# A change to a kernel

A Trainium2 kernel in Tile. Each change is traced through the code before it is run; then its result is given, and at the end why.

## The inputs

From the reference program:

~~~python
D_MODEL = 1024
BATCH = 1
SEQ = 1024
DEPTH = 1
GRID_W = 64
D_MIX = D_MODEL
D_CONV = D_MIX // 2
D_ATTN = D_MIX - D_CONV
HEAD_DIM = 64
N_HEADS = D_ATTN // HEAD_DIM
CONV_WIDTH = 31
NA_ROWS = 8
NA_COLS = 16
D_FF = -(-8 * D_MODEL // (3 * 256)) * 256
D_IN = 2 * D_CONV + 3 * D_ATTN
EPS = 1e-6
kernel_name = "hybrid_conformer_conv_neighbourhood_attn_block"
_drawn_inputs = setup_inputs
def setup_inputs(seed: int = 0) -> dict:
    key = jax.random.key(seed)
    ks = jax.random.split(key, 16)
    f32 = jnp.float32
    n = lambda k, shape, s: (jax.random.normal(k, shape, f32) * s).astype(f32)
    return {
        "x": n(ks[0], (BATCH, SEQ, D_MODEL), 1.0),
        "norm1_g": 1.0 + n(ks[1], (DEPTH, D_MODEL), 0.02),
        "w_in": n(ks[2], (DEPTH, D_MODEL, D_IN), D_MODEL ** -0.5),
        "q_norm_g": 1.0 + n(ks[3], (DEPTH, HEAD_DIM), 0.02),
        "k_norm_g": 1.0 + n(ks[4], (DEPTH, HEAD_DIM), 0.02),
        "rpb": n(ks[5], (DEPTH, N_HEADS, 2 * NA_ROWS - 1, 2 * NA_COLS - 1), 0.1),
        "dw_kernel": n(ks[6], (DEPTH, CONV_WIDTH, D_CONV), CONV_WIDTH ** -0.5),
        "dw_bias": n(ks[7], (DEPTH, D_CONV), 0.02),
        "conv_ln_g": 1.0 + n(ks[8], (DEPTH, D_CONV), 0.02),
        "conv_ln_b": n(ks[9], (DEPTH, D_CONV), 0.02),
        "w_out": n(ks[10], (DEPTH, D_MIX, D_MODEL), D_MIX ** -0.5),
        "norm2_g": 1.0 + n(ks[11], (DEPTH, D_MODEL), 0.02),
        "w_gate": n(ks[12], (DEPTH, D_MODEL, D_FF), D_MODEL ** -0.5),
        "w_up": n(ks[13], (DEPTH, D_MODEL, D_FF), D_MODEL ** -0.5),
        "w_down": n(ks[14], (DEPTH, D_FF, D_MODEL), D_FF ** -0.5),
    }
def setup_inputs(seed=0):
    import zlib
    import numpy as np
    out = dict(_drawn_inputs(seed))
    spreads = {}
    factors = {'norm1_g': 5.151,
     'q_norm_g': 8.0,
     'k_norm_g': 8.0,
     'rpb': 5.783,
     'dw_bias': 11.391,
     'conv_ln_g': 19.796,
     'conv_ln_b': 19.197,
     'norm2_g': 4.093}
    for name, (base, spread) in spreads.items():
        noise = np.random.default_rng([zlib.crc32(name.encode()), seed]).standard_normal(out[name].shape)
        drawn = base * np.exp(spread * noise) if base else spread * noise
        out[name] = __import__('jax').numpy.asarray(drawn.astype(out[name].dtype))
    for name, factor in factors.items():
        out[name] = (out[name] * factor).astype(out[name].dtype)
    return out
~~~

## The kernel

This version passes the check below.

~~~python
import numpy as np
import concourse.bass as bass
import concourse.tile as tile
from concourse import bacc, bass_utils, mybir
F32 = mybir.dt.float32
F32R = mybir.dt.float32r
AF = mybir.ActivationFunctionType
OP = mybir.AluOpType
PSUM = bass.MemoryType.PSUM
P = 128
D = 1024
S = 1024
KB = D // P
DC = 512
NH = 8
HD = 64
CW = 31
FF = 2816
FB = FF // P
EPS = 1e-6
NEG = -1e30
GW = 64
AR = 12
SIDE = (16, 17, 18, 19, 20, 21, 22)
WIN = ((0, 24, 8), (8, 32, 0), (24, 32, 0), (40, 24, 0))
def layout(v):
    f = {k: np.asarray(a)[0] for k, a in v.items()}
    w_in = f["w_in"]
    ag = w_in[:, :2 * DC].reshape(KB, P, 8, P).transpose(2, 1, 0, 3)
    qkv = w_in[:, 2 * DC:].reshape(4, 2, P, 3, 512).transpose(3, 0, 2, 1, 4)
    gu = np.stack([f["w_gate"], f["w_up"]]).reshape(2, KB, P, FB, P).transpose(3, 0, 2, 1, 4)
    wd = f["w_down"].reshape(FB, P, D)
    par = np.concatenate([
        f["norm1_g"].reshape(KB, P).T,
        f["dw_kernel"].reshape(CW, 4, P).transpose(2, 1, 0).reshape(P, 4 * CW),
        f["dw_bias"].reshape(4, P).T,
        f["conv_ln_g"].reshape(4, P).T,
        f["conv_ln_b"].reshape(4, P).T,
        np.concatenate([f["q_norm_g"]] * 2)[:, None],
        np.concatenate([f["k_norm_g"]] * 2)[:, None],
    ], axis=1)
    out = {
        "x": f["x"],
        "xt": f["x"].T.reshape(4, 2, P, 2, 512).transpose(3, 0, 2, 1, 4),
        "ag": ag.reshape(8, P, KB * P),
        "qkv": qkv.reshape(3, 4, P, 1024),
        "wo": f["w_out"],
        "gu": gu.reshape(FB, 2, P, KB * P),
        "wd": wd,
        "g2": f["norm2_g"][None],
        "rpb": f["rpb"],
        "par": par,
    }
    return {k: np.ascontiguousarray(a) for k, a in out.items()}
def body(tc, a):
    from contextlib import ExitStack
    with ExitStack() as ctx:
        build(ctx, tc, a)
def build(ctx, tc, a):
    nc = tc.nc
    pe, act, dve, pool = nc.tensor, nc.scalar, nc.vector, nc.gpsimd
    sb = ctx.enter_context(tc.tile_pool(name="sb", bufs=1))
    ps = ctx.enter_context(tc.tile_pool(name="ps", bufs=1, space=PSUM))
    ctx.enter_context(tc.manual_schedule())
    dr = ctx.enter_context(tc.tile_pool(name="dr", bufs=1, space=bass.MemoryType.DRAM))
    def T(tag, shape, bufs, name, dt=F32):
        return sb.tile(shape, dt, tag=tag, bufs=bufs, name=name)
    def G(name, dt=F32):
        return T("G", [P, 1024], 22, name, dt)
    def R(name):
        return T("R", [P, 1024], 3, name)
    def H(name, dt=F32):
        return T("H", [P, 4096], 6, name, dt)
    def ST(name, dt=F32):
        return T("st", [P, 512], 5, name, dt)
    def PT(name):
        return T("pt", [P, 512], 6, name)
    def SM(name, n=8):
        return T("sm", [P, 8], 16, name)[:, :n]
    def mm(name):
        return ps.tile([P, 512], F32, tag="mm", bufs=4, name=name)
    def tp(name):
        return ps.tile([P, 512], F32, tag="tp", bufs=2, name=name)
    def cv(name):
        return ps.tile([P, 1024], F32, tag="cv", bufs=1, name=name)
    def split(hi, lo, src, sub=(pool,)):
        act.copy(hi, src)
        n = src.shape[-1] // len(sub)
        for i, eng in enumerate(sub):
            sl = slice(i * n, (i + 1) * n)
            eng.tensor_tensor(*[w[..., sl] for w in (lo, src, hi.bitcast(F32))], OP.subtract)
    def mac(acc, l, r, start, stop):
        (lh, ll), (rh, rl) = l, r
        pe.matmul(acc, lh, rh, start=start, stop=False, skip_group_check=True)
        pe.matmul(acc, lh, rl, start=False, stop=False, skip_group_check=True)
        pe.matmul(acc, ll, rh, start=False, stop=stop, skip_group_check=True)
    woven = []
    def weave():
        if woven:
            woven.pop(0)()
    def unravel():
        while woven:
            weave()
    chunks, raws = [], {}
    pos = [0, 0]
    def want(src, name, dst, sub=(pool,)):
        chunks.append((src, name, dst, sub))
    def issue():
        if pos[0] < len(chunks):
            src, name, _, _ = chunks[pos[0]]
            if pos[0] not in raws:
                raws[pos[0]] = R(name + "r")
            d = raws[pos[0]]
            if len(src.shape) == 3:
                d = d.rearrange("p (k m) -> p k m", k=src.shape[1])
            for q in (0, 1) if name == "wk0" else (None,):
                sl = slice(None) if q is None else slice(q * 512, q * 512 + 512)
                (nc.scalar if q == 0 else nc.sync).dma_start(d[:, sl], src[:, sl])
            pos[0] += 1
    def take(n=1, ahead=True):
        for _ in range(n):
            i = pos[1]
            while pos[0] <= i:
                issue()
            _, _, dst, sub = chunks[i]
            hi, lo = dst()
            split(hi, lo, raws.pop(i), sub)
            pos[1] += 1
            if ahead and pos[0] < i + 4:
                issue()
    def take_parts(jobs, n=4, sub=pool):
        i = pos[1]
        hi, lo = chunks[i][2]()
        w = 1024 // n
        def part(o):
            sl = slice(o, o + w)
            split(hi[:, sl], lo[:, sl], raws[i][:, sl], (sub,))
            if o + w == 1024:
                raws.pop(i)
                issue()
        pos[1] += 1
        jobs.extend(lambda o=o: part(o) for o in range(0, 1024, w))
    def g_pair(name, into):
        def dst():
            hl = (G(name + "h", F32R), G(name + "l", F32R))
            into.append(hl)
            return hl
        return dst
    wn = {n: [] for n in range(3)}
    wag = {(i, c): [] for i in range(2) for c in range(4)}
    for k2 in range(4):
        want(a["qkv"][1, k2], f"wk{k2}", g_pair(f"wk{k2}", wn[1]), (dve, pool))
    for c in range(4):
        for i in (1, 0):
            want(a["ag"][4 * i + c], f"ag{i}{c}", g_pair(f"ag{i}{c}", wag[i, c]))
    for n in (0, 2):
        for k2 in range(4):
            want(a["qkv"][n, k2], f"w{n}{k2}", g_pair(f"w{n}{k2}", wn[n]))
    wo, woq = {}, {}
    def wo_dst(d, k0):
        def dst():
            if (d, k0 // 4) not in woq:
                woq[d, k0 // 4] = H(f"wo{d}{k0}", F32R)
            q = woq[d, k0 // 4]
            o = k0 % 4 * 1024
            hl = (q[:, o:o + 1024], q[:, o + 1024:o + 2048])
            for j in range(2):
                wo[d, k0 + j] = [w[:, j * 512:(j + 1) * 512] for w in hl]
            return hl
        return dst
    for d in range(2):
        for k0 in (4, 6, 0, 2):
            want(a["wo"][k0 * P:(k0 + 2) * P, d * 512:(d + 1) * 512].rearrange("(k p) m -> p k m", p=P),
                 f"wo{d}{k0}", wo_dst(d, k0), (pool,) * 4 if d == 0 and k0 < 4 else (pool,))
    hT = [[H(f"hT{h}{w}", F32R).rearrange("p (k s) -> p k s", s=512) for w in range(2)] for h in range(2)]
    x_t, xr = {}, {}
    FIRST, SECOND, ALL = slice(0, 256), slice(256, 512), slice(0, 512)
    def load_x(t):
        x_t[t] = G(f"x{t}")
        nc.sync.dma_start(x_t[t], a["x"][t * P:(t + 1) * P, :])
    def load_xt(h, kp, sl):
        if (h, kp) not in xr:
            xr[h, kp] = G(f"xt{h}{kp}").rearrange("p (k s) -> p k s", s=512)
        for ks in (slice(0, 1), slice(1, 2)) if (h, kp, sl) == (0, 0, FIRST) else (slice(0, 2),):
            nc.sync.dma_start(xr[h, kp][:, ks, sl], a["xt"][h, kp][:, ks, sl])
    xr[0, 0] = G("xt00").rearrange("p (k s) -> p k s", s=512)
    raws[0] = R("wk0r")
    ones = ST("ones")[:, :P]
    ident = T("ident", [P, P], 1, "ident")
    par = T("par", [P, 146], 1, "par")
    for kp in range(4):
        load_xt(0, kp, FIRST)
        if kp < 3:
            issue()
        if kp == 0:
            nc.scalar.dma_start(par, a["par"])
        load_xt(0, kp, SECOND)
    g1 = par[:, 0:8]
    dwk = par[:, 8:132].rearrange("p (c t) -> p c t", t=CW)
    dwb, lng, lnb = par[:, 132:136], par[:, 136:140], par[:, 140:144]
    qg, kg = par[:, 144:145], par[:, 145:146]
    eps = T("eps", [P, 1], 1, "eps")
    dve.memset(eps, EPS)
    warm = SM("warm", 1)
    act.activation(warm, eps, AF.Sqrt)
    pool.memset(ones, 1.0)
    run_up = tp("up")
    for _ in range(11):
        pe.matmul(run_up[:, :P], ones, ones, start=True, stop=True)
    pool.affine_select(ident, ones, pattern=[[-1, P]], compare_op=OP.is_equal, fill=0.0,
                       base=0, channel_multiplier=1)
    qgs = T("qgs", [P, 1], 1, "qgs")
    dve.tensor_scalar(qgs, qg, HD ** -0.5, None, op0=OP.mult)
    t1 = [dr.tile([NH, 16, 15, ncol], F32, name=f"t1{ty}") for ty, ncol in enumerate((24, 32, 24))]
    tf = {(rh, ty): dr.tile([8, 16, NH, AR * t1[ty].shape[-1]], F32, name=f"tf{rh}{ty}")
          for rh in range(2) for ty in range(3)}
    def rstd_of(ss, scale, name):
        n = ss.shape[-1]
        sd = SM(name + "d", n)
        act.activation(sd, ss, AF.Sqrt, bias=eps, scale=scale)
        r = SM(name + "r", n)
        dve.reciprocal(r, sd)
        return r
    r1 = T("r1", [P, 8], 1, "r1")
    def h_split(h, k, sl):
        src = xr[h, k // 2][:, k % 2, sl]
        hi, lo = [w[:, k, sl] for w in hT[h]]
        act.activation(hi, src, AF.Copy, scale=g1[:, k:k + 1])
        dve.scalar_tensor_tensor(lo, src, g1[:, k:k + 1], hi.bitcast(F32), OP.mult, OP.subtract)
    def bn_sum(t, ss=None):
        st, mv = T("bn", [P, 2, 6], 2, f"sb{t}"), SM(f"sv{t}", 2)
        ss = SM(f"s1{t}", 1) if ss is None else ss
        for i in range(2):
            dve.bn_stats(st[:, i], x_t[t][:, i * 512:(i + 1) * 512])
        dve.bn_aggr(mv, st)
        dve.scalar_tensor_tensor(ss, mv[:, 0:1], mv[:, 0:1], mv[:, 1:2], OP.mult, OP.add)
        return ss, 1.0
    def sq_sum(t):
        ss = SM(f"s1{t}", 1)
        act.activation(cv(f"j{t}"), x_t[t], AF.Square, accum_out=ss)
        return ss, 1.0 / D
    def stats1(t):
        ss, scale = (bn_sum if t % 2 else sq_sum)(t)
        sd = SM(f"sd1{t}", 1)
        act.activation(sd, ss, AF.Sqrt, bias=eps, scale=scale)
        dve.reciprocal(r1[:, t:t + 1], sd)
    rb = []
    def r_rows(h):
        if not rb:
            rb.append(G("rb"))
        pt = tp(f"rb{h}")
        for i in range(4):
            pe.transpose(pt[:, i * P:(i + 1) * P], r1[:, 4 * h + i:4 * h + i + 1].to_broadcast([P, P]), ident)
        dve.tensor_copy(rb[0][:, h * 512:(h + 1) * 512], pt)
    def nat(n, t):
        z = mm(f"z{n}{t}")
        h, o = divmod(t * P, 512)
        for k in range(KB):
            mac(z, [q[:, k, o:o + P] for q in hT[h]],
                [q[:, (k % 2) * 512:(k % 2) * 512 + 512] for q in wn[n][k // 2]], k == 0, k == KB - 1)
            weave()
        return z
    u = []
    def span(t):
        lo, hi = max(0, 15 - t), min(S, S + 15 - t)
        return slice(lo, hi), slice(lo + t - 15, hi + t - 15)
    def conv_taps():
        for c in range(4):
            while len(u) <= c or not u[c][1]:
                yield False
            uc = u[c][0]
            acc = cv(f"cv{c}")
            dve.tensor_scalar(acc, uc, dwk[:, c, 15:16], dwb[:, c:c + 1], op0=OP.mult, op1=OP.add)
            yield True
            for t in range(CW):
                if t != 15 and t not in SIDE:
                    o, i = span(t)
                    dve.scalar_tensor_tensor(acc[:, o], uc[:, i], dwk[:, c, t:t + 1], acc[:, o], OP.mult, OP.add)
                    yield True
            for _ in range(2 * len(SIDE)):
                if len(aside) <= c or not aside[c][1]:
                    side()
            dve.tensor_tensor(uc, acc, aside[c][0], OP.add)
            yield True
    aside = []
    def side_taps():
        for c in range(4):
            while len(u) <= c or not u[c][1]:
                yield
            uc = u[c][0]
            pa = G(f"pa{c}")
            aside.append([pa, False])
            for n, t in enumerate(SIDE):
                o, i = span(t)
                if n == 0:
                    pool.memset(pa[:, S - 1:], 0.0)
                    act.activation(pa[:, o], uc[:, i], AF.Copy, scale=dwk[:, c, t:t + 1])
                else:
                    pr = G(f"pr{c}{t}")
                    act.activation(pr[:, o], uc[:, i], AF.Copy, scale=dwk[:, c, t:t + 1])
                    pool.tensor_tensor(pa[:, o], pa[:, o], pr[:, o], OP.add)
                aside[c][1] = n == len(SIDE) - 1
                yield
    sides = side_taps()
    def side():
        next(sides, None)
    conv = conv_taps()
    def pump(n):
        for _ in range(n):
            if not next(conv, False):
                return
    qT, kT = H("qT").rearrange("p (c s) -> p c s", s=S), H("kT").rearrange("p (c s) -> p c s", s=S)
    def head_sq(n, t, z):
        sq, ss = ST(f"sq{n}{t}"), SM(f"s{n}{t}")
        r = r1[:, t:t + 1]
        if n == 1 and t < 4:
            act.activation(sq, z, AF.Square, scale=r)
            dve.tensor_reduce(ss, sq.rearrange("p (h d) -> p h d", d=HD), mybir.AxisListType.X, OP.add)
        else:
            for h in range(NH):
                act.activation(sq[:, h * HD:(h + 1) * HD], z[:, h * HD:(h + 1) * HD], AF.Square, scale=r,
                               accum_out=ss[:, h:h + 1])
        sd = SM(f"d{n}{t}")
        act.activation(sd, ss, AF.Sqrt, bias=eps, scale=1.0 / HD)
        return sd
    def head_scale(n, t, z, sd):
        r = SM(f"r{n}{t}")
        dve.reciprocal(r, sd)
        zn = ST(f"zn{n}{t}")
        dve.scalar_tensor_tensor(zn.rearrange("p (h d) -> p h d", d=HD), z.rearrange("p (h d) -> p h d", d=HD),
                                 r1[:, t:t + 1], r[:, :, None].to_broadcast([P, NH, HD]), OP.mult, OP.mult)
        return zn
    def head_T(n, t, zn):
        pt = tp(f"zt{n}{t}")
        for c in range(4):
            pe.transpose(pt[:, c * P:(c + 1) * P], zn[:, c * P:(c + 1) * P], ident)
        if n == 0:
            q5 = qT.rearrange("p c (h b i j) -> p c h b i j", h=2, b=4, j=16)
            p5 = pt.rearrange("p (c i b j) -> p c i b j", c=4, i=2, j=16)
            for i in range(2):
                act.activation(q5[:, :, t // 4, :, 2 * (t % 4) + i, :], p5[:, :, i], AF.Copy, scale=qgs)
        else:
            act.activation(kT[:, :, t * P:(t + 1) * P], pt.rearrange("p (c s) -> p c s", s=P), AF.Copy, scale=kg)
    vd = dr.tile([S, 512], F32, name="vd")
    def value_out(t, z):
        vs = ST(f"vs{t}")
        act.activation(vs, z, AF.Copy, scale=r1[:, t:t + 1])
        nc.scalar.dma_start(vd[t * P:(t + 1) * P, :], vs)
    pend = []
    def step(post=None, n_taps=4):
        todo = pend[:]
        pend.clear()
        if post is not None:
            pend.append(post)
        behind()
        for f in todo:
            f(n_taps)
        if not todo:
            pump(n_taps)
        side()
    def head_post(n, t, z, lag=7):
        def f(n_taps):
            sd = head_sq(n, t, z)
            pump(2 + {(1, 5): 3, (0, 1): 2}.get((n, t), 0))
            zn = head_scale(n, t, z, sd)
            pump(1)
            woven.extend([lambda: None] * lag)
            woven.append(lambda: head_T(n, t, zn))
        return f
    def glu_step(c, h, part, accs, extra=None):
        acc = accs[part] = mm(f"gl{c}{h}{part}")
        w = [q.rearrange("p (k m) -> p k m", m=P) for q in wag[1 - part, c][0]]
        for k in range(KB):
            mac(acc, [q[:, k, :] for q in w], [q[:, k, :] for q in hT[h]], k == 0, k == KB - 1)
            weave()
        if extra:
            extra(0)
        def gate(n_taps):
            sg = accs["sg"] = ST(f"sg{c}{h}")
            row = rb[0][:, h * 512:(h + 1) * 512]
            dve.tensor_tensor(sg, acc, row, OP.mult)
            act.activation(sg, sg, AF.Sigmoid)
            pump(2 if (c, h) == (1, 0) else 1)
            dve.tensor_tensor(sg, sg, row, OP.mult)
            pump(n_taps - 2)
        def val(n_taps):
            if h == 0:
                u.append([G(f"u{c}"), False])
            dve.tensor_tensor(u[c][0][:, h * 512:(h + 1) * 512], acc, accs["sg"], OP.mult)
            u[c][1] = h == 1
            pump(3)
        step((gate, val)[part])
    aside_dma = []
    def bias_tables():
        neg = G("neg")
        pool.memset(neg, NEG)
        def fill1(ty):
            n = 15 * t1[ty].shape[-1]
            nc.sync.dma_start(t1[ty].rearrange("h j u b -> (h j) (u b)"), neg[:, :n])
        def fill2(rh, ty):
            n = 3 * AR * t1[ty].shape[-1] if ty != 1 else 2 * AR * 32
            for o in range(0, NH * AR * t1[ty].shape[-1], n):
                w = min(n, NH * AR * t1[ty].shape[-1] - o)
                nc.sync.dma_start(tf[rh, ty].rearrange("i j h c -> (i j) (h c)")[:, o:o + w], neg[:, :w])
        def run(ty, j):
            b0, shift = ((max(j - 8, 0), 15), (j, 7), (min(j, 8), 7))[ty]
            o = b0 - j + shift
            nc.sync.dma_start(t1[ty][:, j, :, b0:b0 + 16], a["rpb"][:, :, o:o + 16])
        def rows_of(rh, ty, i):
            ncol = t1[ty].shape[-1]
            a0 = max(i - 4, 0) if rh == 0 else min(i, 4)
            u0 = a0 - i + (7 if rh == 0 else 3)
            nc.sync.dma_start(tf[rh, ty][i, :, :, a0 * ncol:(a0 + 8) * ncol],
                              t1[ty][:, :, u0:u0 + 8, :].rearrange("h j u b -> j h (u b)"))
        for ty in (0, 2, 1):
            fill1(ty)
        for ty in (0, 2, 1):
            aside_dma.extend(lambda ty=ty, j=j: run(ty, j) for j in range(16))
            for rh in range(2):
                aside_dma.append(lambda rh=rh, ty=ty: fill2(rh, ty))
        for ty in (0, 2, 1):
            for rh in range(2):
                aside_dma.extend(lambda rh=rh, ty=ty, i=i: rows_of(rh, ty, i) for i in range(8))
    def behind(n=6):
        for _ in range(n):
            if aside_dma:
                aside_dma.pop(0)()
    def project(n, t, post):
        z = nat(n, t)
        step(post(n, t, z))
    zs = [mm(f"z1{t}") for t in range(4)]
    def four(kp, js, ts):
        for j, t in ((j, t) for j in js for t in ts):
            k = 2 * kp + j
            mac(zs[t], [q[:, k, t * P:(t + 1) * P] for q in hT[0]],
                [q[:, j * 512:(j + 1) * 512] for q in wn[1][kp]], k == 0, k == KB - 1)
    for kp in range(4):
        parts = []
        take_parts(parts, 2, dve)
        for j in range(2):
            h_split(0, 2 * kp + j, FIRST)
            parts[j]()
        for j in range(2):
            h_split(0, 2 * kp + j, SECOND)
        if kp == 1:
            for t in range(4):
                load_x(t)
        if kp < 3:
            four(kp, (0, 1), (0, 1))
            four(kp, (0, 1), (2, 3))
    take(1, False)
    for t in range(4):
        stats1(t)
    for t in range(4):
        four(3, (0, 1), (t,))
        if t < 3:
            head_post(1, t, zs[t], 2)(4)
    pend.append(head_post(1, 3, zs[3], 2))
    for q in range(4):
        load_xt(1, q, ALL)
    for t in range(4, 8):
        load_x(t)
    take(1)
    r_rows(0)
    for k in range(4):
        h_split(1, k, ALL)
    accs = {}
    glu_step(0, 0, 0, accs)
    for k in range(4, KB):
        h_split(1, k, ALL)
    ss = SM("s14", 4)
    for t in range(4, 8):
        bn_sum(t, ss[:, t - 4:t - 3])
    act.activation(ss, ss, AF.Sqrt, bias=eps)
    dve.reciprocal(r1[:, 4:], ss)
    glu_step(0, 0, 1, accs)
    accs = {}
    glu_step(0, 1, 0, accs)
    glu_step(0, 1, 1, accs, lambda _: r_rows(1))
    for t in range(4, 8):
        project(1, t, head_post)
        if t in (4, 6):
            take()
        if t == 4:
            bias_tables()
    for c in range(1, 4):
        for h in range(2):
            accs = {}
            for part in range(2):
                glu_step(c, h, part, accs)
                if c < 3 and part == 0 or c == 3 and (h, part) != (1, 1):
                    take(2 if c == 3 and h == part == 0 else 1)
    for t in range(8):
        project(0, t, head_post)
        if t % 2 == 0:
            take()
    def table(rh, ty):
        n = AR * t1[ty].shape[-1]
        src = tf[rh, ty].rearrange("i j h c -> (i j) (h c)")
        if rh == 0 and ty == 0:
            parts = [(G(f"tab{k}")[:, :n * min(3, NH - 3 * k)], 3 * k) for k in range(3)]
        else:
            parts = [(H(f"tab{rh}{ty}")[:, :NH * n], 0)]
        heads = []
        for w, h0 in parts:
            nc.sync.dma_start(w, src[:, h0 * n:h0 * n + w.shape[-1]])
            heads += [w[:, o:o + n] for o in range(0, w.shape[-1], n)]
        return heads
    vwt, vw = {}, {}
    def load_vw(cb, g):
        c0, ncol, _ = WIN[cb]
        if g % 2 == 0:
            vwt[cb, g // 2] = G(f"vw{cb}{g}").rearrange("p (g d) -> p g d", d=512)
        vw[cb, g] = vwt[cb, g // 2][:4 * ncol, g % 2, :]
        nc.sync.dma_start(vw[cb, g], vd.rearrange("(r c) d -> r c d", c=GW)[g * 4:g * 4 + 4, c0:c0 + ncol, :])
    k4 = kT.rearrange("p c (r w) -> p c r w", w=GW)
    order = [(rh, cb) for cb in (0, 3, 1, 2) for rh in range(2)]
    tab, es, pTs, os_, at, sums, pp, mx = {}, {}, {}, {}, {}, {}, {}, {}
    def score_mm(i):
        s_, hp = divmod(i, 4)
        rh, cb = order[s_]
        t = rh * 4 + cb
        c0, ncol, _ = WIN[cb]
        out = []
        for hh in range(2):
            s = mm(f"s{i}{hh}")[:, :AR * ncol]
            pe.matmul(s, qT[hh * HD:(hh + 1) * HD, hp, t * P:(t + 1) * P],
                      k4[hh * HD:(hh + 1) * HD, hp, rh * 4:rh * 4 + AR, c0:c0 + ncol], start=True, stop=True)
            out.append(s)
        return out
    def score_max(i, hh, s):
        s_, hp = divmod(i, 4)
        rh, cb = order[s_]
        if i not in es:
            es[i] = G(f"e{i}").rearrange("p (h n) -> p h n", h=2)[:, :, :AR * WIN[cb][1]]
            sums[i] = SM(f"rs{i}", 2)
        mx[i, hh] = SM(f"mx{i}{hh}", 1)
        dve.tensor_tensor_reduce(out=es[i][:, hh], in0=s[hh], in1=tab[rh, cb][2 * hp + hh], scale=-1.0,
                                 scalar=3.0e38, op0=OP.add, op1=OP.min, accum_out=mx[i, hh])
    def score_exp(i, hh):
        e = es[i][:, hh]
        act.activation(e, e, AF.Exp, bias=mx.pop((i, hh)), scale=-1.0, accum_out=sums[i][:, hh:hh + 1])
    def both(i, s):
        for hh in range(2):
            score_max(i, hh, s)
            score_exp(i, hh)
    def score_norm(i):
        rs = sums.pop(i)
        dve.reciprocal(rs, rs)
        for hh in range(2):
            pool.tensor_scalar(es[i][:, hh], es[i][:, hh], rs[:, hh:hh + 1], 1.0, op0=OP.mult, op1=OP.mult)
    def flip(i):
        s_, hp = divmod(i, 4)
        m = 4 * WIN[order[s_][1]][1]
        pp[i] = cv(f"p{i}")
        for hh in range(2):
            pt = pp[i][:, hh * 512:hh * 512 + 384]
            for g in range(3):
                pe.transpose(pt[:m, g * P:(g + 1) * P], es[i][:, hh, g * m:(g + 1) * m], ident)
        pTs[i] = [PT(f"pT{i}{hh}").rearrange("p (n q) -> p n q", q=P)[:m, :3] for hh in range(2)]
    def flip_out(i, hh):
        m = pTs[i][hh].shape[0]
        (dve.tensor_copy, act.copy)[hh](pTs[i][hh], pp[i][:m, hh * 512:hh * 512 + 384].rearrange(
            "p (n q) -> p n q", q=P))
    def weigh(i):
        s_, hp = divmod(i, 4)
        rh, cb = order[s_]
        if hp == 0:
            os_[s_] = tp(f"o{s_}").rearrange("p (c q) -> p c q", c=4)
        for g in range(3):
            for hh in range(2):
                c = (2 * hp + hh) * HD
                pe.matmul(os_[s_][hh * HD:(hh + 1) * HD, hp], vw[cb, rh + g][:, c:c + HD], pTs[i][hh][:, g],
                          start=g == 0, stop=g == 2)
    def evac_hi(s_):
        rh, cb = order[s_]
        if rh == 0:
            at[cb] = [G(f"at{cb}{w}", F32R).rearrange("p (c t q) -> p c t q", c=4, t=2) for w in range(2)]
        act.copy(at[cb][0][:, :, rh], os_[s_])
    def evac_lo(s_, cs=slice(0, 4)):
        rh, cb = order[s_]
        hi, lo = [w[:, cs, rh] for w in at[cb]]
        dve.tensor_tensor(lo, os_[s_][:, cs], hi.bitcast(F32), OP.subtract)
    def value(t):
        z = nat(2, t)
        step(lambda n_taps: (value_out(t, z), pump(n_taps)))
    jobs = []
    def load_window(cb):
        for g in range(4):
            load_vw(cb, g)
    for t in range(6):
        value(t)
        if t == 2:
            while aside_dma:
                behind()
            tab[0, 0] = table(0, 0)
        if t == 3:
            tab[1, 0] = table(1, 0)
            tab[0, 3] = table(0, 2)
    act.activation(warm, eps, AF.Exp)
    s0 = score_mm(0)
    both(0, s0)
    pump(200)
    value(6)
    for g in range(3):
        load_vw(0, g)
    s1 = score_mm(1)
    value(7)
    score_norm(0)
    both(1, s1)
    step()
    load_vw(0, 3)
    load_window(3)
    tab[1, 3] = table(1, 2)
    xd = dr.tile([S, D], F32, name="xd")
    cm, x2, xn = [], {}, {}
    def lhs(k, t):
        if k < 4:
            return [w[:, k, t * P:(t + 1) * P] for w in cm]
        return [w[:, k - 4, t // 4, :] for w in at[t % 4]]
    def proj(t, d, acc, ks):
        for k in ks:
            mac(acc, lhs(k, t), wo[d, k], k == 4, k == 3)
            weave()
    def conv_T(t):
        y = cv(f"y{t}")[:, :512] if t in (0, 3) else tp(f"y{t}")
        for c in range(4):
            pe.transpose(y[:, c * P:(c + 1) * P], u[c][0][:, t * P:(t + 1) * P], ident)
        return y
    cs = {}
    def conv_stats(t, y):
        st6, mv, sd = SM(f"bs{t}", 6), SM(f"bm{t}", 2), SM(f"bd{t}", 1)
        dve.bn_stats(st6, y)
        dve.bn_aggr(mv, st6)
        act.activation(sd, mv[:, 1:2], AF.Sqrt, bias=eps)
        cs[t] = y, mv, sd
        if 1 <= t <= 4:
            conv_scale(t - 1)
        if t >= 4:
            conv_scale(t)
    def conv_scale(t):
        y, mv, sd = cs.pop(t)
        r = SM(f"br{t}", 1)
        dve.reciprocal(r, sd)
        if t % 2 == 0:
            xx = G(f"xh{t}")
            xh.extend([xx[:, :512], xx[:, 512:]])
        if t >= 6:
            dve.tensor_scalar(xh[t], y, mv[:, 0:1], r, op0=OP.subtract, op1=OP.mult)
        else:
            nb = SM(f"bb{t}", 1)
            dve.scalar_tensor_tensor(nb, mv[:, 0:1], -1.0, r, OP.mult, OP.mult)
            act.activation(xh[t], y, AF.Identity, bias=nb, scale=r)
    def conv_silu(h, c):
        y = tp(f"z{h}{c}")
        for i in range(4):
            pe.transpose(y[:, i * P:(i + 1) * P], xh[4 * h + i][:, c * P:(c + 1) * P], ident)
        act.activation(y, y, AF.Silu, bias=lnb[:, c:c + 1], scale=lng[:, c:c + 1])
        hi, lo = [w[:, c, h * 512:(h + 1) * 512].rearrange("p (b i j) -> p i b j", b=4, j=16) for w in cm]
        split(hi, lo, y.rearrange("p (i b j) -> p i b j", b=4, j=16), (dve,))
    def rows(ap, t):
        rh, cb = divmod(t, 4)
        return ap.rearrange("(h i w) d -> h i w d", h=2, w=GW)[rh, :, cb * 16:cb * 16 + 16, :]
    def load_x2(t):
        x2[t] = G(f"x2{t}")
        nc.sync.dma_start(x2[t], rows(a["x"], t))
    def resid(t, d, acc):
        dve.tensor_tensor(x2[t][:, d * 512:(d + 1) * 512], acc, x2[t][:, d * 512:(d + 1) * 512], OP.add)
    acc0, xh = [], []
    def attn_half(t):
        acc0.append(mm(f"pj{t}"))
        proj(t, 0, acc0[t], range(4, 8))
    def fill(*ks):
        if not acc0:
            act.activation(warm, eps, AF.Sqrt)
            acc0.append(mm("pj0"))
        proj(0, 0, acc0[0], ks)
    for i in range(2, 32 + 2, 2):
        last = i == 32
        if i == 4:
            tab[0, 1] = tab[0, 2] = table(0, 1)
        if i == 8:
            tab[1, 1] = tab[1, 2] = table(1, 1)
        if i in (6, 12):
            load_window(i // 6)
        if i in (14, 22):
            take_parts(jobs)
        ss = [] if last else [score_mm(i), score_mm(i + 1)]
        if last:
            fill(4, 5)
        if last:
            score_norm(31)
            flip(30)
            flip_out(30, 1)
            flip_out(30, 0)
            weigh(28)
            evac_lo(6)
            weigh(29)
            flip(31)
            flip_out(31, 1)
            flip_out(31, 0)
            fill(6)
            weigh(30)
            break
        sa, sc = ss
        score_max(i, 0, sa)
        score_max(i, 1, sa)
        flip(i - 2)
        score_norm(i - 1)
        score_max(i + 1, 0, sc)
        score_exp(i, 0)
        flip_out(i - 2, 0)
        flip_out(i - 2, 1)
        score_exp(i, 1)
        if i > 2:
            weigh(i - 4)
        if i % 4 == 0 and i > 4:
            evac_lo(i // 4 - 2)
        score_norm(i)
        if i > 2:
            weigh(i - 3)
        score_exp(i + 1, 0)
        flip(i - 1)
        if i % 4 == 2 and i > 2:
            evac_hi(i // 4 - 1)
        flip_out(i - 1, 1)
        score_max(i + 1, 1, sc)
        score_exp(i + 1, 1)
        flip_out(i - 1, 0)
        if jobs:
            jobs.pop(0)()
    fill(7)
    cm += [H(f"cm{w}", F32R).rearrange("p (k s) -> p k s", s=S) for w in range(2)]
    conv_stats(0, conv_T(0))
    woven.extend([lambda: (weigh(31), evac_hi(7), evac_lo(7)), lambda: conv_stats(1, conv_T(1)), lambda: None])
    for t in range(2, 8):
        woven.extend([lambda t=t: conv_stats(t, conv_T(t)), lambda: None])
    take()
    attn_half(1)
    take()
    attn_half(2)
    attn_half(3)
    cc = cv("pj45")
    acc0 += [cc[:, :512], cc[:, 512:]]
    proj(4, 0, acc0[4], range(4, 8))
    act.activation(warm, eps, AF.Silu)
    conv_silu(0, 0)
    proj(5, 0, acc0[5], range(4, 8))
    for t in range(6):
        load_x2(t)
    later = [(0, c) for c in range(1, 4)] + [(1, c) for c in range(4)]
    woven.extend(lambda q=q: conv_silu(*q) for q in later)
    for ts in (range(4), (4, 5)):
        for k in range(4):
            for t in ts:
                mac(acc0[t], lhs(k, t), wo[0, k], False, k == 3)
                if t % 2:
                    weave()
        for t in ts:
            resid(t, 0, acc0[t])
    for t in range(6, 8):
        load_x2(t)
        acc0.append(mm(f"pj{t}"))
        proj(t, 0, acc0[t], (4, 5, 6, 7, 0, 1, 2, 3))
        take(2)
        resid(t, 0, acc0[t])
    sd2 = {}
    def norm2(t):
        nc.sync.dma_start(xd[t * P:(t + 1) * P, :], x2[t])
        ss = SM(f"s2{t}", 1)
        act.activation(cv(f"jk{t}"), x2[t], AF.Square, accum_out=ss)
        sd2[t] = SM(f"r2{t}d", 1)
        act.activation(sd2[t], ss, AF.Sqrt, bias=eps, scale=1.0 / D)
    def norm2_out(t):
        r = SM(f"r2{t}r", 1)
        dve.reciprocal(r, sd2[t])
        xn[t] = G(f"xn{t}")
        dve.scalar_tensor_tensor(xn[t], x2[t], r, g2b, OP.mult, OP.mult)
    HK, QF = KB // 2, FB // 2
    raw_gu, top, tsum = {}, {}, {}
    def load_gu(i, j):
        if i < FB:
            raw_gu[i, j] = R(f"gu{i}{j}")
            nc.sync.dma_start(raw_gu[i, j], a["gu"][ms[i], j])
    def lr(w):
        return w[:, :512], w[:, 512:]
    def t_sums(i, ns):
        (b11, b21), (b12, b22) = lr(raw_gu[i, 0]), lr(raw_gu[i, 1])
        for n in ns:
            if n in (1, 3):
                tsum[i, n // 2] = G(f"ts{i}{n}")
            o = lr(tsum[i, (n - 1) // 2])[(n - 1) % 2]
            l, r = ((b12, b11), (b22, lr(tsum[i, 0])[0]), (b22, b12), (b21, lr(tsum[i, 0])[1]))[n - 1]
            dve.tensor_tensor(o, l, r, OP.subtract)
    ORDER = ("m1", "m6", "m2", "m5", "m7", "m3", "m4")
    ms = [m + h * QF for m in range(QF) for h in range(2)]
    products = [(i, p) for p in ("m1", "m2", "m6", "m5", "m7", "m4", "m3") for i in range(2)]
    products += [(i, p) for i in range(2, FB) for p in ORDER]
    tasks = list(products)
    def prep(n=1):
        for _ in range(n):
            if not tasks:
                return
            i, p = tasks.pop(0)
            if i < 2:
                if i == 1 and p in ("m6", "m5"):
                    t_sums(i, (1, 2) if p == "m6" else (3, 4))
            elif p == "m1":
                t_sums(i, (1, 2))
            elif p == "m6":
                t_sums(i, (3, 4))
            b = {"m1": (0, 0), "m2": (0, 1), "m3": (1, 1)}.get(p)
            n = {"m5": 0, "m6": 1, "m7": 2, "m4": 3}.get(p)
            src = lr(raw_gu[i, b[0]])[b[1]] if b else lr(tsum[i, n // 2])[n % 2]
            top[i, p] = lr(G(f"t{i}{p}", F32R))
            split(*top[i, p], src, (dve,) if i < 2 and p in ("m1", "m2", "m6", "m5") else (pool,))
            if (i, p) == (0, "m2"):
                load_gu(1, 1)
            if (i, p) == (1, "m5"):
                load_gu(2, 0)
            if (i, p) == (0, "m3"):
                load_gu(2, 1)
            if (i, p) == (1, "m3"):
                load_gu(3, 0)
            if i > 1 and p == "m2":
                load_gu(i + 1, 1)
            if i > 1 and p == "m3":
                load_gu(i + 2, 0)
    h2 = []
    sn, sop = {}, {}
    def s_sum(t, ns, eng):
        (x11, x12), (x21, x22) = lr(xn[t]), lr(xn[t + 4])
        for n in ns:
            if n == 1:
                sn[t] = G(f"sn{t}")
            s1, s2 = lr(sn[t])
            o, l, r, op = ((s1, x21, x22, OP.add), (s2, s1, x11, OP.subtract),
                           (x21, x11, x21, OP.subtract), (x12, x12, s2, OP.subtract))[n - 1]
            eng.tensor_tensor(o, l, r, op)
    def s_rows(n, t):
        return {"S1": lambda: sn[t][:, :512], "S2": lambda: sn[t][:, 512:], "S3": lambda: xn[t + 4][:, :512],
                "S4": lambda: xn[t][:, 512:], "A22": lambda: xn[t + 4][:, 512:]}[n]()
    def s_T(n, kb):
        if kb == 0:
            if n == "S4":
                q = [lr(G(f"S4{i}", F32R)) for i in range(HK)]
                sop[n] = [[w[h] for w in q] for h in range(2)]
            else:
                q = H(n, F32R).rearrange("p (w k s) -> p w k s", w=2, s=512)
                sop[n] = [[q[:, h, i] for i in range(HK)] for h in range(2)]
                sop[n, "all"] = [q[:, h] for h in range(2)]
        two = kb == 2
        pt = cv("sp") if two else tp("sq")
        for j in range(1 + two):
            for t in range(4):
                pe.transpose(pt[:, j * 512 + t * P:j * 512 + (t + 1) * P],
                             s_rows(n, t)[:, (kb + j) * P:(kb + j + 1) * P], ident)
        if two and n != "S4":
            split(*[w[:, kb:kb + 2].rearrange("p k s -> p (k s)") for w in sop[n, "all"]], pt, (dve,))
        else:
            for j in range(1 + two):
                split(sop[n][0][kb + j], sop[n][1][kb + j], lr(pt)[j] if two else pt, (dve,))
    def s_weave(n):
        skip = lambda: None
        parts = [lambda kb=kb: s_T(n, kb) for kb in range(3)]
        woven.extend([skip, skip, skip, skip, parts[0], parts[1], parts[2]] if n == "S2" else
                     [parts[0], skip, parts[1], skip, parts[2]])
    g2b = G("g2b")
    nc.sync.dma_start(g2b, a["g2"].to_broadcast([P, D]))
    for i, j in ((0, 0), (0, 1), (1, 0)):
        load_gu(i, j)
    h2 += [H(f"h2{w}", F32R).rearrange("p (k s) -> p k s", s=512) for w in range(2)]
    beside = {t: {4: [lambda t=t: norm2_out(t - 1)]} for t in range(1, 8)}
    for t in (2, 3):
        beside[t][5] = [lambda t=t: t_sums(0, (2 * t - 3, 2 * t - 2))]
    for t, s, kbs in ((5, 0, (0, 1, 2)), (6, 0, (3, 4, 5)), (7, 0, (6, 7))):
        for n, kb in enumerate(kbs):
            at_ = n if t == 7 else 2 * n + (n == 2)
            beside[t].setdefault(at_, []).append(lambda kb=kb: t2_one(kb))
    beside[6].setdefault(1, []).append(lambda: s_sum(0, (1, 2), dve))
    beside[7].setdefault(2, []).append(lambda: s_sum(1, (1, 2), dve))
    beside[7].setdefault(6, []).append(lambda: s_sum(2, (1, 2), dve))
    def t2_one(kb):
        pt = tp(f"t20{kb}")
        for i in range(4):
            pe.transpose(pt[:, i * P:(i + 1) * P], xn[i][:, kb * P:(kb + 1) * P], ident)
        split(h2[0][:, kb, :512], h2[1][:, kb, :512], pt, (dve,))
    for t in range(8):
        for n in range(KB):
            woven.append(lambda fs=beside.get(t, {}).get(n, ()): [f() for f in fs])
        acc = mm(f"pk{t}")
        proj(t, 1, acc, (4, 5, 6, 7, 0, 1, 2, 3))
        unravel()
        resid(t, 1, acc)
        norm2(t)
        if t in (3, 4, 5, 6):
            prep()
    sop["A11"], sop["A12"] = ([[w[:, o + k] for k in range(HK)] for w in h2] for o in (0, HK))
    sd = dr.tile([QF, P, 7 * 512], F32, name="sd")
    LEFT = {"m1": "A11", "m2": "A12", "m3": "S4", "m4": "A22", "m5": "S1", "m6": "S2", "m7": "S3"}
    gt, bank, sl, u2, late = {}, {}, {}, {}, []
    def product(i, p):
        w = {"m1": "A", "m2": "A", "m7": "D", "m4": "D"}.get(p, "B")
        if p in ("m1", "m6", "m7"):
            bank[i, w] = (tp if w == "D" and i > 1 else mm)(f"{w}{i}")
        acc, (th, tl), s = bank[i, w], top.pop((i, p)), sop[LEFT[p]]
        for k in range(HK):
            mac(acc, [q[:, k * P:(k + 1) * P] for q in (th, tl)], [s[h][k] for h in range(2)],
                k == 0 and p in ("m1", "m6", "m7"), k == HK - 1)
            weave()
        return acc
    def evac(i, p, acc):
        if p == "m1":
            gt[i] = G(f"g{i}")
        l, r = lr(gt[i])
        if p == "m1":
            (act.copy if i else dve.tensor_copy)(l, acc)
        elif p == "m6":
            u2[i] = ST(f"u2{i}")
            dve.tensor_tensor(u2[i], acc, l, OP.add)
        elif p == "m2":
            sl[i] = ST(f"sl{i}") if i < 2 else acc
            act.activation(sl[i], acc, AF.Silu)
        elif p == "m5":
            dve.tensor_tensor(r, acc, l, OP.add)
        elif p == "m7":
            dve.tensor_tensor(r, acc, r, OP.add)
        elif p == "m3":
            dve.tensor_tensor(l, acc, l, OP.add)
            dve.tensor_tensor(l, sl[i], l, OP.mult)
            keep(i, 0, l)
        else:
            dve.tensor_tensor(acc, acc, u2[i], OP.add)
            act.activation(acc, acc, AF.Silu)
            def f():
                dve.tensor_tensor(r, acc, r, OP.mult)
                keep(i, 1, r)
            late.append(f)
    kept = {}
    def keep(i, j, w):
        k, h = divmod(i, 2)
        kept[h, j] = w
        if (j, h) != (1, 0):
            c = {(0, 0): 4, (0, 1): 5, (1, 1): 6}[j, h]
            nc.sync.dma_start(sd[k][:, c * 512:(c + 1) * 512], w)
        seen.add((i, j))
        if all((2 * k + hh, jj) in seen for hh in range(2) for jj in range(2)):
            g11, g21, g12, g22 = kept[0, 0], kept[0, 1], kept[1, 0], kept[1, 1]
            q = [G(f"sd{k}{n}") for n in range(2)]
            (s1, s2), (s3, s4) = lr(q[0]), lr(q[1])
            def f(n):
                o, x, y, op = ((s1, g21, g22, OP.add), (s2, s1, g11, OP.subtract),
                               (s3, g11, g21, OP.subtract), (s4, g12, s2, OP.subtract))[n]
                dve.tensor_tensor(o, x, y, op)
                if n in (1, 3):
                    nc.sync.dma_start(sd[k][:, n // 2 * 1024:n // 2 * 1024 + 1024], q[n // 2])
            extra.extend(lambda n=n: f(n) for n in range(4))
    seen, extra = set(), []
    SEQ = ("m1", "m2", "m6", "m5", "m7", "m3", "m4")
    COL = {"m1": 4, "m2": 5, "m6": 1, "m5": 0, "m7": 2, "m3": 3, "m4": 6}
    items = [(p, k) for p in SEQ for k in range(QF)]
    wd, sraw, blk, t2, ops, om = {}, {}, {}, {}, {}, {}
    def load_wd(k, h):
        if k not in wd:
            wd[k] = G(f"wd{k}")
        nc.sync.dma_start(wd[k][:, h * 512:(h + 1) * 512], a["wd"][k, :, h * 512:(h + 1) * 512])
    def load_item(n):
        if n >= len(items):
            return
        p, k = items[n]
        if n % 2 == 0:
            sraw[n // 2] = R(f"sr{n}")
        w = lr(sraw[n // 2])[n % 2]
        nc.sync.dma_start(w, sd[k][:, COL[p] * 512:(COL[p] + 1) * 512])
        if p == "m1":
            load_wd(k, 0)
        if p == "m2":
            load_wd(k + QF, 0)
            load_wd(k, 1)
        if p == "m6":
            load_wd(k + QF, 1)
    def t2_at(k):
        if 0 not in t2:
            t2[0] = H("t2")
        return (t2[0] if k < 8 else om["m1"])[:, k % 8 * 512:k % 8 * 512 + 512]
    def prep_item(n):
        if n >= len(items):
            return
        p, k = items[n]
        load_item(n + 4)
        if n % 2 == 0:
            blk[n // 2] = H(f"op{n}", F32R).rearrange("p (n w s) -> p n w s", n=2, s=512)
        q = blk[n // 2][:, n % 2]
        w1, w2 = wd[k], wd.get(k + QF)
        if p == "m2":
            dve.tensor_tensor(w1[:, :512], w1[:, 512:], w1[:, :512], OP.subtract)
        if p == "m6":
            dve.tensor_tensor(t2_at(k), w2[:, 512:], w1[:, :512], OP.subtract)
        if p == "m7":
            dve.tensor_tensor(w1[:, 512:], w2[:, 512:], w1[:, 512:], OP.subtract)
        if p == "m4":
            dve.tensor_tensor(w2[:, :512], w2[:, :512], t2_at(k), OP.subtract)
        src = {"m1": lambda: w1[:, :512], "m2": lambda: w2[:, :512], "m3": lambda: w2[:, 512:],
               "m4": lambda: w2[:, :512], "m5": lambda: w1[:, :512], "m7": lambda: w1[:, 512:],
               "m6": lambda: t2_at(k)}[p]()
        split(q[:, 0], q[:, 1], lr(sraw[n // 2])[n % 2], (dve,))
        split(q[:, 2], q[:, 3], src, (dve,))
        ops[n] = q
    n_prep = [0]
    def prep_items(n):
        for _ in range(n):
            prep_item(n_prep[0])
            n_prep[0] += 1
    NEXT = {"m2": "S2", "m6": "S1", "m5": "S3", "m7": "A22", "m4": "S4"}
    for n, (i, p) in enumerate(products):
        if i == 0 and p in NEXT:
            s_weave(NEXT[p])
        acc = product(i, p)
        for t in {3: (0, 1), 4: (2, 3), 5: (4,), 6: (5,), 7: (6,), 8: (7,)}.get(n, ()):
            s_sum(t % 4, (3 + t // 4,), pool)
        evac(i, p, acc)
        if n == 0:
            norm2_out(7)
            act.activation(warm, eps, AF.Silu)
            s_sum(3, (1, 2), dve)
        if late and p != "m4":
            late.pop(0)()
        if extra and p in ("m2", "m5", "m7", "m6"):
            extra.pop(0)()
        prep({1: 0, 2: 0, 3: 2, 5: 2}.get(n, 1))
        if i == FB - 1 and p in ("m2",):
            for q in range(4):
                load_item(q)
        if i == FB - 1 and p in ("m5", "m7", "m3", "m4"):
            prep_items(1)
    while late:
        late.pop(0)()
    while extra:
        extra.pop(0)()
    GA = [mm(f"A{t}d") for t in range(4)]
    GB = [tp("B0d"), tp("B1d"), *lr(cv("B2d"))]
    res = {}
    def load_res(p, t):
        tok, d = {"m2": (0, 0), "m3": (0, 1), "m4": (1, 0), "m7": (1, 1)}[p]
        res[p, t] = ST(f"res{p}{t}")
        nc.sync.dma_start(res[p, t], xd[(4 * tok + t) * P:(4 * tok + t + 1) * P, d * 512:(d + 1) * 512])
    def store(p, t, w):
        tok, d = {"m2": (0, 0), "m3": (0, 1), "m4": (1, 0), "m7": (1, 1)}[p]
        (nc.scalar if p == "m4" else nc.sync).dma_start(
            rows(a["out"], 4 * tok + t)[:, :, d * 512:(d + 1) * 512], w)
    def quarter(w, o, t):
        return w[:, o + t * 512:o + t * 512 + 512]
    def finish(p, t):
        acc = (GA if p in ("m1", "m2", "m7", "m4") else GB)[t]
        if p == "m1":
            if t == 0:
                om["m1"] = H("om1")
            (dve.tensor_copy, act.copy)[t % 2](quarter(om["m1"], 2048, t), acc)
        elif p == "m2":
            dve.tensor_tensor(res[p, t], acc, res[p, t], OP.add)
            store(p, t, res[p, t])
        elif p == "m6":
            if t == 0:
                om["u"] = H("ou")
            dve.tensor_tensor(quarter(om["u"], 0, t), acc, quarter(om["m1"], 2048, t), OP.add)
        elif p == "m5":
            dve.tensor_tensor(quarter(om["u"], 2048, t), acc, quarter(om["m1"], 2048, t), OP.add)
        else:
            w = {"m7": quarter(om["u"], 2048, t), "m3": quarter(om["m1"], 2048, t), "m4": quarter(om["u"], 0, t)}[p]
            dve.tensor_tensor(w, acc, w, OP.add)
            store(p, t, w)
    def add_res(p, t):
        w = {"m7": quarter(om["u"], 2048, t), "m3": quarter(om["m1"], 2048, t), "m4": quarter(om["u"], 0, t)}[p]
        pool.tensor_tensor(w, w, res[p, t], OP.add)
    def down(n, t):
        p, k = items[n]
        acc, q = (GA if p in ("m1", "m2", "m7", "m4") else GB)[t], ops[n]
        mac(acc, [q[:, h, t * P:(t + 1) * P] for h in range(2)], [q[:, 2 + h] for h in range(2)],
            k == 0 and p in ("m1", "m6", "m7"), k == QF - 1)
    for s, p in enumerate(SEQ):
        for k in range(QF - 2):
            n = s * QF + k
            for t in range(4):
                down(n, t)
            prep_items(1)
            if p == "m2" and k < 4:
                load_res(p, k)
            for q, at_, k0 in (("m7", "m7", 0), ("m4", "m7", 4), ("m3", "m3", 0)):
                if p == at_ and 0 <= k - k0 < 4:
                    load_res(q, k - k0)
                if p == at_ and 0 <= k - k0 - 2 < 4:
                    add_res(q, k - k0 - 2)
        for ts in ((0,), (1,), (2, 3)):
            for t in ts:
                for k in (QF - 2, QF - 1):
                    down(s * QF + k, t)
            for t in ts:
                finish(p, t)
            if 1 in ts or 3 in ts:
                prep_items(1)
            if p == "m7" and 0 in ts:
                add_res("m4", 3)
def kernel(**inputs):
    arrays = layout(inputs)
    nc = bacc.Bacc("TRN2", target_bir_lowering=False, num_devices=1, dynamic_dma_scratch_size=64)
    aps, ins = {}, {}
    for k, v in arrays.items():
        ins[f"in_{k}"] = v
        aps[k] = nc.dram_tensor(f"in_{k}", v.shape, mybir.dt.from_np(v.dtype), kind="ExternalInput").ap()
    aps["out"] = nc.dram_tensor("out_0_dram", (S, D), F32, kind="ExternalOutput").ap()
    with tile.TileContext(nc) as tc:
        body(tc, aps)
    r = bass_utils.run_bass_kernel_spmd(nc, [ins], core_ids=[0])
    return r.results[0]["out_0_dram"][None]
~~~

## The check

Each version is built for the chip and then run in the instruction-level simulator with its race detector on. The run must end, and the outputs must be finite and agree with the reference within bounds. A version can fail by a data race, a semaphore race, a deadlock, NaN or inf, wrong values, a read of memory that it has not written, or a refusal by the build. The simulator fills memory that was never written with NaN and refuses most reads of bytes that still belong to an earlier tile. Tile gives a tile its slot at its first write; tiles of one tag take their slots in the order in which the code first writes them, while other ready work may be reordered; a deadlock over slots is found when the kernel is built.

## Change 1, to the kernel above

~~~diff
--- before.py
+++ after.py
@@ -94,6 +94,8 @@
         pe.matmul(acc, lh, rh, start=start, stop=False, skip_group_check=True)
         pe.matmul(acc, lh, rl, start=False, stop=False, skip_group_check=True)
         pe.matmul(acc, ll, rh, start=False, stop=stop, skip_group_check=True)
+    def lr(w):
+        return w[:, :512], w[:, 512:]
     woven = []
     def weave():
         if woven:
@@ -252,8 +254,8 @@
         for i in range(4):
             pe.transpose(pt[:, i * P:(i + 1) * P], r1[:, 4 * h + i:4 * h + i + 1].to_broadcast([P, P]), ident)
         dve.tensor_copy(rb[0][:, h * 512:(h + 1) * 512], pt)
-    def nat(n, t):
-        z = mm(f"z{n}{t}")
+    def nat(n, t, bank=mm):
+        z = bank(f"z{n}{t}")
         h, o = divmod(t * P, 512)
         for k in range(KB):
             mac(z, [q[:, k, o:o + P] for q in hT[h]],
@@ -521,9 +523,10 @@
         rh, cb = order[s_]
         t = rh * 4 + cb
         c0, ncol, _ = WIN[cb]
+        s2 = cv(f"s{i}") if i > 0 and i % 2 == 0 else None
         out = []
         for hh in range(2):
-            s = mm(f"s{i}{hh}")[:, :AR * ncol]
+            s = (mm(f"s{i}{hh}") if s2 is None else lr(s2)[hh])[:, :AR * ncol]
             pe.matmul(s, qT[hh * HD:(hh + 1) * HD, hp, t * P:(t + 1) * P],
                       k4[hh * HD:(hh + 1) * HD, hp, rh * 4:rh * 4 + AR, c0:c0 + ncol], start=True, stop=True)
             out.append(s)
@@ -552,15 +555,14 @@
     def flip(i):
         s_, hp = divmod(i, 4)
         m = 4 * WIN[order[s_][1]][1]
-        pp[i] = cv(f"p{i}")
-        for hh in range(2):
-            pt = pp[i][:, hh * 512:hh * 512 + 384]
+        pp[i] = [mm(f"p{i}{hh}") for hh in range(2)]
+        for hh, pt in enumerate(pp[i]):
             for g in range(3):
                 pe.transpose(pt[:m, g * P:(g + 1) * P], es[i][:, hh, g * m:(g + 1) * m], ident)
         pTs[i] = [PT(f"pT{i}{hh}").rearrange("p (n q) -> p n q", q=P)[:m, :3] for hh in range(2)]
     def flip_out(i, hh):
         m = pTs[i][hh].shape[0]
-        (dve.tensor_copy, act.copy)[hh](pTs[i][hh], pp[i][:m, hh * 512:hh * 512 + 384].rearrange(
+        (dve.tensor_copy, act.copy)[hh](pTs[i][hh], pp[i][hh][:m, :384].rearrange(
             "p (n q) -> p n q", q=P))
     def weigh(i):
         s_, hp = divmod(i, 4)
@@ -605,13 +607,9 @@
     for g in range(3):
         load_vw(0, g)
     s1 = score_mm(1)
-    value(7)
+    step()
     score_norm(0)
     both(1, s1)
-    step()
-    load_vw(0, 3)
-    load_window(3)
-    tab[1, 3] = table(1, 2)
     xd = dr.tile([S, D], F32, name="xd")
     cm, x2, xn = [], {}, {}
     def lhs(k, t):
@@ -719,6 +717,8 @@
         score_norm(i)
         if i > 2:
             weigh(i - 3)
+        else:
+            z7 = nat(2, 7, tp)
         score_exp(i + 1, 0)
         flip(i - 1)
         if i % 4 == 2 and i > 2:
@@ -727,6 +727,11 @@
         score_max(i + 1, 1, sc)
         score_exp(i + 1, 1)
         flip_out(i - 1, 0)
+        if i == 2:
+            value_out(7, z7)
+            load_vw(0, 3)
+            load_window(3)
+            tab[1, 3] = table(1, 2)
         if jobs:
             jobs.pop(0)()
     fill(7)
@@ -782,8 +787,6 @@
         if i < FB:
             raw_gu[i, j] = R(f"gu{i}{j}")
             nc.sync.dma_start(raw_gu[i, j], a["gu"][ms[i], j])
-    def lr(w):
-        return w[:, :512], w[:, 512:]
     def t_sums(i, ns):
         (b11, b21), (b12, b22) = lr(raw_gu[i, 0]), lr(raw_gu[i, 1])
         for n in ns:
~~~

### Trace

1. The hunks, in order.
- `lr` moves to the top of `build`; no buffer changes.
- `nat` gains `bank=mm`, so its accumulator may come from another PSUM tag.
- `score_mm`: for even `i` above 0, both halves come from one `cv` tile (1024 fp32, 2 banks); otherwise from two `mm` tiles.
- `flip`/`flip_out`: `pp[i]` becomes two `mm` tiles in place of one `cv` tile.
- Before the loop: `value(7)`, `load_vw(0, 3)`, `load_window(3)` and `tab[1, 3]` go, and `step()` moves ahead of `score_norm(0)`.
- Loop, `i == 2`: `z7 = nat(2, 7, tp)`, then at the end `value_out(7, z7)`, the window loads and the table.
- The later `def lr` is removed.

2. Names. `lr` is defined before `score_mm` calls it, and no assignment in `build` rebinds it. `t_sums`, `s_sum` and `evac` still find it by closure. `s2` is local to `score_mm`. The tile name `s10` now occurs for `mm` (i=1, hh=0) and for `cv` (i=10) in the same pool. Could the repeated name clash? Every tile passes an explicit `tag`, so slots follow the tag, and `tp("sq")` already creates many tiles of one name in that pool. Closed.

3. PSUM space and shapes. `mm` 4 banks, `tp` 2, `cv` 2: 8 in all, unchanged. `lr(s2)[hh][:, :AR * ncol]` is at most 12*32 = 384 fp32 starting at column 0 or 512, so each matmul stays in one bank. The two `hh` matmuls use row tiles at partitions 0 and 64, which the Trainium skill forbids in one bank at once. Here they target columns 0 and 512 of the tile, two different banks. The transposes write `pt[:m, g*P:(g+1)*P]`, 384 columns of a 512-column tile, and `[:m, :384]` reads exactly those.

4. Slots of `mm` before the loop. `z5` is released by its post inside `value(6)`. `s0` is released by `both(0, s0)`. Then `z6`, `s10`, `s11` are live, 3 of 4. The moved `step()` pops the post of `value(6)` and writes rows 768 to 895 of `vd`, releasing `z6`. `both(1, s1)` releases s1's pair.

5. Slots of `mm` in trip i=2. `score_mm(3)` takes 2 and `flip(0)` takes 2, so 4 of 4. `flip(1)` needs 2 more, and `s31` is still unread: `score_max(i + 1, 1, sc)` stands after `flip(i - 1)`. Could this deadlock? Before `flip(1)` come `score_max(3, 0, sc)`, `flip_out(0, 0)` and `flip_out(0, 1)`, which free three slots. A strict rotation would hand `p11` the slot of `s31`, but slots come from a free pool. The long-lived `u` tiles among rotating `G` tiles already need that. Even under rotation, VectorE's `score_max(3,1)` waits for nothing that `flip(1)` produces. Two tiles fit in three free slots.

6. A middle trip, i=16: `score_mm(17)` 2, `flip(14)` 2, three freed, `flip(15)` 2. By the end `score_max(17,1)` and both `flip_out(15,·)` have freed everything. i=30 is the same. Last trip: `fill(4, 5)` takes `pj0`; `flip(30)` takes 2, 3 live; both `flip_out(30,·)` precede `flip(31)`, 3 live again. Then `pj1`, `pj2`, `pj3` need 3 slots, after `flip_out(31,·)`. Four live at most.

7. The single `cv` slot. Its last user before i=2 is the fourth conv accumulator. `pump(200)` covers 4 channels of 1 + 23 + 1 steps = 100, so `tensor_tensor(uc, acc, ...)` has been emitted before `score_mm(2)`. In each trip `score_max(i,0)` and `score_max(i,1)` read the `cv` tile, and the next `cv` first write is `score_mm(i+2)`. At i=32 there is no score, and `conv_T(0)` takes `cv` after `s30` was read. No user of `cv` remains between, since `flip` left it.

8. The `tp` tag. `z7` takes one of 2. Is any `head_T` still woven? The post of `project(0, 7)` runs in the step of `value(0)` and adds 8 entries. `value(1)` has 8 weaves, so `woven` is empty by the time of `nat(2, 7, tp)`. `weigh(0)` first takes `tp` at i=4, after `value_out(7, z7)` at i=2. The accumulation starts with `k == 0` for `start=True` in its own bank, so its bits are cleared there and no other group shares the bank.

9. Operands of `z7`. It reads `hT[1]` (2 `H` tiles) and `wn[2]` (8 `G` tiles), both now living longer. `H`: qT, kT, hT[1] pair, `tab[1,0]`, `tab[0,3]` make 6 of 6 through i=2. `table(1, 2)` requests `H` after `z7`, and so does `table(0, 1)` at i=4; the two slots of `hT[1]` serve them. `table(1, 1)` at i=8 takes the slot of `tab[1,0]`, last read in score 7. No `H` request stands between the pre-loop and `z7`.

10. `G`, 22 slots, at `score_max(3, 0)`, the last `G` first write before `z7`: `wn[2]` 8, `u` 4, `tab0..2` at most 3, `vwt[0,0]` and `vwt[0,1]` 2, `es` 0 to 3 at most 4. Total at most 21. `neg`, `rb`, `pa`, `pr` are finished after the conv. `es[0]` is freed by `flip(0)` too, after its normalised reading. After `z7` eight slots open, and `load_window(3)` asks 2. Closed by the count.

11. Who writes `vd` before its reads? `load_vw(0, g)` for g=0..2 reads tokens up to 767, so value tiles 0 to 5. The post of tile 5 runs in `value(6)` before these loads. g=3 reads 768 to 1023: tile 6 in the moved `step()`, tile 7 in `value_out(7, z7)`, which precedes `load_vw(0, 3)` in code. The store is on the scalar queue and the load on sync. The Trainium skill says only the completion semaphore orders such DMAs; `vd` is a pool tile, so the dependency is tracked and waited for.

12. First use of the delayed objects. `vw[0,3]` is wanted by `weigh(4)` (rh=1, g=2) at i=8. `vw[3,·]` by `weigh(8)` at i=12. `tab[1,3]` by `score_max(12,·)`. All come after i=2. Reads of `at`, `evac_hi` and `evac_lo` did not move.

13. Removed work of `value(7)`'s step: `behind`, `pump`, `side`. `aside_dma` was drained at t == 2 and conv and sides are exhausted, so nothing is lost. `score_norm(0)` still follows `score_exp(0,·)`. `vs7` takes an `ST` slot with few live. VectorE's `tensor_tensor_reduce` has one PSUM input as before, the other being the SBUF table.

14. Engine-order cycle in i=2. PE: scores 2 and 3, `flip(0)`, `z7`, `flip(1)`. `z7` waits for nothing later. `flip(1)` waits for `score_norm(1)` on GpSimd, whose `es[1]` predates the loop and whose reciprocal stands on VectorE behind `score_max(2, 0)` and `score_max(2, 1)`, both fed from earlier PE work. ACT's `value_out(7)` stands after `score_exp(3,1)`, both fed from earlier PE and DVE work. No cycle.

15. Weighing: no fault survived. The riskiest new access is the `p(i-1)` pair taken from `mm` while `s(i+1)1` is unread; the lines `score_max(i + 1, 0, sc)` and the two `flip_out(i - 2, ·)` before it leave three slots free. The next is the `G` peak of at most 21 in 22. The forecast is a pass.

Verdict before the run: it passes the check (chance of passing: 92 in 100).

### Result

The version passed the check.

## Why change 1 passed

A near version deadlocked:

~~~text
DeadlockException: Deadlock detected!
Tile s0_2059 (needed by I-2060, InstMatmult from kernel.py::530) is waiting for a slot of tag 'cv' of pool 'ps' (bufs=1); all of that tag's slots are held by cv3_1858.
If the tiles on a line above must be live at the same time, raise bufs= for their tag or give some of them another tag.
  line 1111, in kernel: with tile.TileContext(nc) as tc:
~~~

From that version to this one:

~~~diff
--- before.py
+++ after.py
@@ -255,6 +255,6 @@
             pe.transpose(pt[:, i * P:(i + 1) * P], r1[:, 4 * h + i:4 * h + i + 1].to_broadcast([P, P]), ident)
         dve.tensor_copy(rb[0][:, h * 512:(h + 1) * 512], pt)
-    def nat(n, t):
-        z = mm(f"z{n}{t}")
+    def nat(n, t, bank=mm):
+        z = bank(f"z{n}{t}")
         h, o = divmod(t * P, 512)
         for k in range(KB):
@@ -524,5 +524,5 @@
         t = rh * 4 + cb
         c0, ncol, _ = WIN[cb]
-        s2 = cv(f"s{i}") if i % 2 == 0 else None
+        s2 = cv(f"s{i}") if i > 0 and i % 2 == 0 else None
         out = []
         for hh in range(2):
@@ -608,11 +608,7 @@
         load_vw(0, g)
     s1 = score_mm(1)
-    value(7)
+    step()
     score_norm(0)
     both(1, s1)
-    step()
-    load_vw(0, 3)
-    load_window(3)
-    tab[1, 3] = table(1, 2)
     xd = dr.tile([S, D], F32, name="xd")
     cm, x2, xn = [], {}, {}
@@ -722,4 +718,6 @@
         if i > 2:
             weigh(i - 3)
+        else:
+            z7 = nat(2, 7, tp)
         score_exp(i + 1, 0)
         flip(i - 1)
@@ -730,4 +728,9 @@
         score_exp(i + 1, 1)
         flip_out(i - 1, 0)
+        if i == 2:
+            value_out(7, z7)
+            load_vw(0, 3)
+            load_window(3)
+            tab[1, 3] = table(1, 2)
         if jobs:
             jobs.pop(0)()
~~~

The risk is the single `cv` slot, shared by the convolution accumulators and, after this change, by the even score tiles. `score_mm(0)` and `both(0, s0)` stand before `pump(200)`, which issues the remaining taps of the fourth accumulator and its last read, `dve.tensor_tensor(uc, acc, aside[c][0], OP.add)`. The guard `i > 0 and i % 2 == 0` keeps score 0 in two `mm` tiles. The first score in `cv` is then number 2, issued after the convolution has ended. Each later one follows both `score_max` reads of the previous one in the code, and no other tile takes `cv` in between, since `flip` no longer uses it.

The near version lacked `i > 0`. Its message says that `s0_2059` waits for tag `cv` with bufs=1, held by `cv3_1858`. The remaining accesses of `cv3` come behind `both(0, s0)` in the code, and `score_max` on VectorE needs `s0`, so under `tc.manual_schedule()` neither side can proceed. The message names the slot and its holder. The VectorE order as the closing edge comes from the code and is likely.

The move of tile 7 to `nat(2, 7, tp)` is not what cures that message. It adds its own demands, which fit: one of two `tp` slots before `weigh(0)`, and a peak of at most 21 of 22 `G` tiles.

On a chip. No chip run of this version is shown, and a pass in the simulator leaves that open.

The trace in hindsight. The forecast was right. Step 7 decided it: the trace counts 4 × 25 = 100 conv steps inside `pump(200)`, before `score_mm(2)` takes `cv`. It did not spell out that `score_mm(0)` stands before that pump and depends on the `i > 0` guard, and step 15 ranked the `mm` pair and the `G` peak as riskier. Recounted: `mm` peak 4 of 4, `H` 6 of 6, `G` at most 8+4+3+2+4 = 21, window rows 0 to 767 from value tiles 0 to 5. One sentence of step 2 is false as written: "Every tile passes an explicit `tag`" holds for the tiles of pool `ps`, which is what the argument needs, but the tiles of `dr`, such as `vd`, pass only a name. Step 2 also missed a second repeated name: `s30` is both an `mm` tile (i=3, hh=0) and a `cv` tile (i=30). Steps 2 and 5 rested partly on builder behaviour (repeated names, slots from a free pool); the pass settles that the names `s10` and `s30` in two tags and the slot demand of `flip(1)` build.

To carry over. When a tile is moved to a tag with one slot, find the code position of the previous holder's last access and compare it with the new tile's first write, for the first trip called outside the loop as well as for the loop trips.
